# A change to a kernel

A Trainium2 kernel in raw Bass. Each change is traced through the code before it is run; then its result is given, and at the end why.

## The inputs

From the reference program:

~~~python
D_MODEL = 1024
BATCH = 1
SEQ = 1024
DEPTH = 2
N_META = 16
GRID_W = 64
EPS = 1e-6
N_FOURIER_GROUPS = 4
FOURIER_GROUP_DIM = 64
D_FOURIER = N_FOURIER_GROUPS * FOURIER_GROUP_DIM
N_Q_HEADS = 6
N_KV_HEADS = 2
HEAD_DIM = 128
Q_BLOCK = 128
ROPE_THETA = 10000.0
D_ATTN = N_Q_HEADS * HEAD_DIM
D_KV = N_KV_HEADS * HEAD_DIM
D_IN_AB = D_FOURIER + D_ATTN + 2 * D_KV
D_MIX_AB = D_FOURIER + D_ATTN
N_HGRN_HEADS = 8
HGRN_KEY_DIM = 128
HGRN_VAL_DIM = D_MODEL // N_HGRN_HEADS
D_HGRN_F = N_HGRN_HEADS * HGRN_KEY_DIM
D_HGRN_V = N_HGRN_HEADS * HGRN_VAL_DIM
D_IN_C = 3 * D_HGRN_F + 2 * D_HGRN_V
CHUNK = 64
D_FF = 4 * D_MODEL
N_EVEN = (DEPTH + 1) // 2
N_ODD = DEPTH // 2
kernel_name = 'hybrid_fourier_gqa_hgrn2_encoder'
_drawn_inputs = setup_inputs
def setup_inputs(seed: int = 0) -> dict:
    key = jax.random.key(seed)
    ks = jax.random.split(key, 16)
    nrm = lambda k, shape, fan_in: jax.random.normal(k, shape, jnp.float32) * (fan_in ** -0.5)
    gain = lambda k, shape: 1.0 + 0.02 * jax.random.normal(k, shape, jnp.float32)
    return {
        'x': jax.random.normal(ks[0], (BATCH, SEQ, D_MODEL), jnp.float32),
        'meta_tokens': jax.random.normal(ks[1], (N_META, D_MODEL), jnp.float32),
        'mix_norm_gain': gain(ks[2], (DEPTH, D_MODEL)),
        'ab_w_in': nrm(ks[3], (N_EVEN, D_MODEL, D_IN_AB), D_MODEL),
        'ab_q_gain': gain(ks[4], (N_EVEN, HEAD_DIM)),
        'ab_k_gain': gain(ks[5], (N_EVEN, HEAD_DIM)),
        'ab_w_out': nrm(ks[6], (N_EVEN, D_MIX_AB, D_MODEL), D_MIX_AB),
        'c_w_in': nrm(ks[7], (N_ODD, D_MODEL, D_IN_C), D_MODEL),
        'c_lb_logits': 0.5 * jax.random.normal(ks[8], (DEPTH, 2, D_HGRN_F), jnp.float32),
        'c_o_gain': gain(ks[9], (N_ODD, D_HGRN_V)),
        'c_w_out': nrm(ks[10], (N_ODD, D_HGRN_V, D_MODEL), D_HGRN_V),
        'mlp_norm_gain': gain(ks[11], (DEPTH, D_MODEL)),
        'mlp_w1': nrm(ks[12], (DEPTH, D_MODEL, D_FF), D_MODEL),
        'mlp_w2': nrm(ks[13], (DEPTH, D_FF, D_MODEL), D_FF),
        'final_norm_gain': gain(ks[14], (D_MODEL,)),
    }
def setup_inputs(seed=0):
    import zlib
    import numpy as np
    out = dict(_drawn_inputs(seed))
    spreads = {}
    factors = {'mix_norm_gain': 4.12,
     'ab_q_gain': 8.0,
     'ab_k_gain': 8.0,
     'c_lb_logits': 3.766,
     'c_o_gain': 22.396,
     'final_norm_gain': 8.235,
     'mlp_norm_gain': 5.954}
    for name, (base, spread) in spreads.items():
        noise = np.random.default_rng([zlib.crc32(name.encode()), seed]).standard_normal(out[name].shape)
        drawn = base * np.exp(spread * noise) if base else spread * noise
        out[name] = __import__('jax').numpy.asarray(drawn.astype(out[name].dtype))
    for name, factor in factors.items():
        out[name] = (out[name] * factor).astype(out[name].dtype)
    return out
~~~

## The kernel

This version passes the check below. Parts that the changes do not touch are left out, as marked.

~~~python
from contextlib import ExitStack
import numpy as np
import concourse.bass as bass
from concourse import mybir
F32 = mybir.dt.float32
F32R = mybir.dt.float32r
U8 = mybir.dt.uint8
ALU = mybir.AluOpType
ACT = mybir.ActivationFunctionType
AX = mybir.AxisListType
P = 128
D_MODEL = 1024
KT = D_MODEL // P
N_META = 16
SEQ = 1024
TOK = N_META + SEQ
CB = 348
T = 3 * CB
TT = T // 9
EPS = 1e-6
GRID_W = 64
NQ, NKV, HD = 6, 2, 128
GRP = NQ // NKV
D_FOURIER = 256
FG = 64
D_IN_AB = D_FOURIER + (NQ + 2 * NKV) * HD
HALF = TOK // 2
DN = 105
DM = 261
NH = 8
D_IN_C = 5 * D_MODEL
FF = 4 * D_MODEL
# ... lines 33 to 39 stand in the diff
def level_span(lv):
    m = LEVELS[lv - 1]
    return (0, TOK, m) if m < N_META else (N_META, SEQ, m)
ROUNDS = ((1, 2, 3, 4), (5, 6, 7, 8), (0,))
LEVELS = (1, 2, 4, 8, 16, 32, 64)
def encoder(nc, x, meta, mix_gain, ab_w_in, q_gain, k_gain, ab_w_out, c_w_in, lb_logits, o_gain,
            c_w_out, mlp_gain, w1, w2, final_gain, identity, cos_tab, sin_tab, dft_feat, dft_tok,
            masks, out):
    ctx = ExitStack()
    with ctx:
        base = 16512
        row = T * 4
        def at(name, shape, dt, offset):
            return nc.alloc_sbuf_tensor_at(name, shape, dt, offset=base + offset, align_bytes=4)
# ... lines 54 to 58 left out
        o_x = o_h + 8 * row
        xh = at("xh", [P, KT, T], F32R, o_x)
        xl = at("xl", [P, KT, T], F32R, o_x + 8 * row)
        o_d = o_x + 16 * row
        o_t = o_d + 16 * row
        tmp = at("tmp", [P, 2, T], F32, o_t)
        ssq = at("ssq", [P, T], F32, o_t + 2 * row)
        rms = at("rms", [P, T], F32, o_t + 3 * row)
        o_c = o_t + 4 * row
        ident = at("ident", [P, P], F32, o_c)
        ones = at("ones", [P, P], F32, o_c + 512)
        small = at("small", [P, SROWS], F32, o_c + 1024)
        lbt = at("lbt", [P, 2, 16], F32, o_c + 1024 + 328)
# ... lines 72 to 79 stand in the diff
        y = at("y", [P, 8, T], F32, o_d)
        vf = at("vf", [P, 2, T], F32, o_d + 8 * row)
        rot = at("rot", [P, T], F32, o_d + 10 * row)
        sint = at("sint", [P, T], F32, o_d + 11 * row)
        cost = at("cost", [P, T], F32, o_t + 2 * row)
        kh = at("kh", [P, 2, T], F32R, o_d + 12 * row)
        kl = at("kl", [P, 2, T], F32R, o_d + 14 * row)
        gf = at("gf", [P, 5, 512], F32, o_d + 13 * row)
# ... lines 88 to 100 stand in the diff
        al = at("al", [P, 2, CH, T], F32R, o_d + 8 * row)
        zf = at("zf", [P, 2, T], F32, o_d)
        zq = at("zq", [P, T], F32, o_d + 2 * row)
        zi = at("zi", [P, T], F32, o_d + 3 * row)
        kp = at("kp", [P, T], F32, o_d + 3 * row)
        qq = at("qq", [P, 2, T], F32, o_d + 4 * row)
        kk = at("kk", [P, 2, T], F32, o_d + 6 * row)
        fd = at("fd", [P, 2, T], F32, o_d + 8 * row)
        o_v = o_d + 10 * row
# ... lines 110 to 113 left out
        dgo = at("dgo", [P, T], F32, o_v + 9216 + row)
        oh = at("oh", [P, T], F32R, o_v + 9216)
        ol = at("ol", [P, T], F32R, o_v + 9216 + row)
# ... lines 117 to 119 left out
        stb = at("stb", [P, 8, P], F32, o_t + 2 * row)
        assert o_m + 1024 <= o_t
        mskf = at("mskf", [P, 8, P], F32, o_v + 9216)
        xo = at("xo", [P, KT, T], F32, o_d)
        ost = at("ost", [P, 8, 1024], F32, o_x)
        assert base + e_c <= 229344
        ps = ctx.enter_context(nc.psum_tensor("ps", [P, 8, 512], F32))
# ... lines 127 to 178 left out
        av_h = sem("v_high")
        av_l = sem("v_low")
        a_qh = sem("q_high")
        a_ql = sem("q_low")
        a_s = sem("scores_ready")
        a_nb = sem("exp_bias_ready")
        a_exp = sem("exp_done")
        a_p = sem("probs_ready")
        a_t = sem("probs_transposed")
        a_ph = sem("probs_high")
        a_pl = sem("probs_low")
        a_pv = sem("attn_ready")
        a_ev = sem("attn_copied")
# ... lines 192 to 238 left out
        OG, QG, KG, LB = 40, 48, 49, 50
        def pieces(a):
            return a.rearrange("p (a b) -> p a b", b=CB)
        def outp(s):
            return ps[:, 3 * s:3 * s + 3, 0:CB]
        def hg_unit(hd, j):
            return U_HG + 9 + (hd - 1) * 6 + j
        def hg_out(hd, j):
# ... lines 247 to 252 stand in the diff
            nc.sync.dma_start(ident[:], identity).then_inc(s_const, 16)
            small_rows = ((mix_gain, 0, 16), (mlp_gain, 16, 16), (final_gain, 32, 8), (o_gain, 40, 8),
                          (q_gain, 48, 1), (k_gain, 49, 1), (lb_logits, 50, 32))
            for src, r0, n in small_rows:
                nc.sync.dma_start(srow[r0:r0 + n, :], src).then_inc(s_rows, 16)
            nc.sync.dma_start(xst[0:N_META, 0, :], meta).then_inc(s_x[0], 16)
            for i in range(1, 9):
                nc.sync.dma_start(xst[:, i, :], x_rows[(i - 1) * P:i * P, :]).then_inc(s_x[i], 16)
            def load(unit, slot, dst, src, first=False):
                if not first:
                    sp.wait_ge(w_split, unit - 1)
                    nc.sync.sem_inc(c_sp, 1)
                nc.sync.dma_start(dst(raw[:, slot, :]), src).then_inc(w_land[slot], 16)
# ... lines 266 to 269 left out
            def flat(a):
                return a
            v_in = ab_w_in.rearrange("(k p) n -> p k n", p=P)
            for j, col in enumerate(AB_COLS):
                load(U_MIX0 + j, j % 2, k8, v_in[:, :, col * P:(col + 1) * P], first=j < 2)
# ... lines 275 to 283 left out
            def mlp(layer, u0):
                v1 = w1[layer].rearrange("(k p) n -> p k n", p=P)
                v2 = w2[layer].rearrange("(c k p) n -> p c k n", p=P, k=CH)
                def up(c, u):
                    for j in range(CH):
                        load(u + j, j % 2, k8, v1[:, :, bass.ds(c * (CH * P) + j * P, P)])
                def down(c, u):
                    for j in range(CH):
                        load(u + j, j % 2, k4, v2[:, c, :, j * 2 * P:(j + 1) * 2 * P] if isinstance(c, int)
                             else v2[:, bass.ds(c, 1), :, j * 2 * P:(j + 1) * 2 * P].rearrange("p o k n -> p (o k) n"))
                up(0, u0)
                with sp.Fori(0, 3) as i:
# ... lines 296 to 304 left out
            def head_in(unit, slot, section, hd):
                load(unit, slot, k8, v_c[:, :, section, bass.ds(hd * P, P)])
            def head_out(unit, slot, hd):
                load(unit, slot, flat, c_w_out[bass.ds(hd * P, P), :])
# ... lines 309 to 315 left out
            def head_loads(hd):
                u = hg_unit(hd, 0)
                for j, (section, of) in enumerate(((1, 1), (2, 1), (0, 1), (None, -1), (3, 1), (4, 0))):
                    if section is None:
# ... lines 320 to 335 left out
        def _(pool):
            one = ones[:, 0:1].to_broadcast([P, 1024])
            def split(unit, slot, n_slot, first=False):
# ... lines 339 to 341 left out
                nc.gpsimd.tensor_tensor(wsp[:, slot, 0, :], raw[:, slot, :], one, ALU.mult).then_inc(w_high, 1)
                pool.wait_ge(w_high, unit + 1)
                nc.gpsimd.tensor_tensor(wsp[:, slot, 1, :], raw[:, slot, :], wsp[:, slot, 0, :], ALU.subtract).then_inc(w_split, 1)
            pool.wait_ge(v_init, 1)
            for u in range(2):
                split(u, u % 2, 16, first=True)
            with pool.Fori(1, (U_MLP1 + 64) // 2) as i:
# ... lines 349 to 351 left out
        def _(act):
            A = nc.scalar.activation
            for i in range(9):
                t0, n = in_block(i)
                act.wait_ge(t_rdy, 2 * i + 2)
                A(h[:, 4:8, t0:t0 + n], ps[:, (2 * i + 1) % 8, :].rearrange("p (k t) -> p k t", k=4)[:, :, 0:n], ACT.Copy).then_inc(t_act, 1)
            def finish(n, k, split=True):
# ... lines 359 to 362 left out
                if split:
                    A(xh[:, k, :], h[:, k, :], ACT.Copy, scale=small[:, NORM_COL[n] + k:NORM_COL[n] + k + 1]).then_inc(n_hi, 1)
                if k >= 3:
                    act.wait_ge(n_ssq, 7 * n + k - 2)
                A(ssq[:] if k == 0 else tmp[:, k % 2, :], h[:, k, :], ACT.Square).then_inc(n_sq, 1)
            def norm(n):
                act.wait_ge(n_sum, n + 1)
                A(stat[0:TT, 0, :], ps[0:TT, 6, 0:9], ACT.Sqrt, bias=eps[0:TT, :], scale=1.0 / D_MODEL).then_inc(n_sd, 1)
                for c in range(3):
                    act.wait_ge(n_bc, 3 * n + c + 1)
                    A(rms[:, c * CB:(c + 1) * CB], ps[:, (7, 6, 7)[c], 0:CB], ACT.Copy).then_inc(n_rc, 1)
            act.wait_ge(g_lb, 3)
            A(lbt[:, :, :], lbt[:, :, :], ACT.Exp).then_inc(g_lba, 1)
# ... lines 376 to 379 left out
            for j in range(5):
                rows = min(DN, HALF + 1 - j * DN)
                act.wait_ge(f_s1, j + 1)
                A(gf[0:rows, j, :], ps[0:rows, j, :], ACT.Copy).then_inc(f_g, 1)
            for ft in range(2):
                act.wait_ge(f_ab, ft + 1)
                for hm in range(2):
                    ins = A(bsin[:, ft, hm, :], ps[:, ((7, 0), (3, 4))[ft][hm], 0:DM], ACT.Copy)
                    ins.then_inc(f_b, 1)
            for jj in range(8):
# ... lines 390 to 394 left out
                A(y[:, 5, :], tmp[:, jj % 2, :], ACT.Square).then_inc(r_sq, 1)
                if jj < 2:
                    if jj == 1:
                        act.wait_ge(r_k, 1)
                    for c in range(3):
                        act.wait_ge(r_kp, 3 * jj + c + 1)
                        A(y[:, 4, c * CB:(c + 1) * CB], ps[:, (6, 7, 6)[c], 0:CB], ACT.Sqrt, bias=eps[:, :], scale=1.0 / HD).then_inc(r_kq, 1)
                    act.wait_ge(r_k, jj + 1)
                    A(kh[:, jj, :], tmp[:, jj % 2, :], ACT.Copy).then_inc(r_kh, 1)
            act.wait_ge(r_ss, 6)
            A(qsc[0:TT, :, :], ps[0:TT, 7, 0:96].rearrange("p (h c) -> p h c", c=16)[:, :, 0:9], ACT.Sqrt,
              bias=eps[0:TT, :], scale=1.0 / HD).then_inc(r_qr, 1)
            for g in range(5):
# ... lines 408 to 442 stand in the diff
            norm(1)
            def hidden(e, l, c0, j):
                act.wait_ge(z_free, e + (j + 1))
                A(tmp[:, j % 2, :], tmp[:, j % 2, :], ACT.Square).then_inc(l_s, 1)
                act.wait_ge(l_s, l + (j + 1))
                A(ah[:, c0, j, :], tmp[:, j % 2, :], ACT.Copy).then_inc(l_h, 1)
            def mlp(layer, e0, n_next, split):
                l0 = 32 * layer
                for j in range(CH):
                    hidden(e0, l0, 0, j)
                with act.Fori(0, 3) as i:
# ... lines 454 to 462 left out
            def gates(hd):
                for d in range(2):
                    A(zf[:, d, 0:TOK], zf[:, d, 0:TOK], ACT.Sigmoid).then_inc(h_sg, 1)
                A(zq[:, 0:TOK], zq[:, 0:TOK], ACT.Silu).then_inc(h_sg, 1)
            def o_copy(hd):
                for r, group in enumerate(ROUNDS):
# ... lines 469 to 471 left out
                    A(tmp[:, 0, t0:t0 + n], ps[:, 6 + r % 2, 0:n], ACT.Copy).then_inc(h_oe, 1)
                act.wait_ge(h_oe, 3 * hd + 3)
                A(sqo[:], tmp[:, 0, :], ACT.Square).then_inc(h_osq, 1)
            def o_norm(hd):
                act.wait_ge(h_os, hd + 1)
                A(stat[0:TT, 0, :], ps[0:TT, 7, 0:9], ACT.Sqrt, bias=eps[0:TT, :], scale=1.0 / P).then_inc(h_sd, 1)
                A(tmp[:, 1, :], tmp[:, 1, :], ACT.Silu).then_inc(h_gt, 1)
                act.wait_ge(h_og, hd + 1)
                A(oh[:], tmp[:, 0, :], ACT.Copy).then_inc(h_oh, 1)
            def v_copy(hd):
                for r, group in enumerate(ROUNDS):
                    c0, n, rows = group[0], len(group), in_block(group[0])[1]
                    act.wait_ge(h_vt, 3 * hd + (r + 1))
                    A(vt[0:rows, c0:c0 + n, :], ps[0:rows, 6 + r % 2, 0:n * P].rearrange("p (a b) -> p a b", b=P), ACT.Copy).then_inc(h_ve, 1)
            def pair_keys(hd, lv):
# ... lines 487 to 491 left out
                for s in range(2):
                    src, dst = (a.rearrange("p (b s j) -> p b s j", s=2, j=m)[:, :, s, :] for a in (kk[:, s, t0:t0 + n], kp[:, t0:t0 + n]))
                    ins = A(dst, src, ACT.Copy)
                ins.then_inc(h_kh, 1)
            def state_parts(hd):
                for r in range(4):
# ... lines 498 to 500 left out
                    if r == 0:
                        A(kt[0:N_META, 0, 0, :], bank[0:N_META, 0, :], ACT.Copy)
                        A(kt[:, 0, 1:4, :], bank[:, 1:4, :], ACT.Copy).then_inc(h_ke, 1)
                    else:
                        A(kt[:, d, c0:c0 + 4, :], bank, ACT.Copy).then_inc(h_ke, 1)
                for r in range(4):
                    act.wait_ge(h_ds, 4 * hd + (r + 1))
                    bank = ps[:, 6 + r % 2, :].rearrange("p (a b) -> p a b", b=P)
                    dst = (st[:, 0:4, :], st[:, 4:8, :], stb[:, 0:4, :], stb[:, 4:8, :])[r]
                    A(dst, bank, ACT.Copy).then_inc(h_de, 1)
# ... lines 511 to 530 left out
            for i in range(8):
                act.wait_ge(e_t, 8 + i + 1)
                A(ost[:, i, 512:1024], ps[:, (8 + i) % 8, :], ACT.Copy).then_inc(e_a, 1)
        @block.vector
        def _(dve):
            V = nc.vector
            steps = [0]
            def done(ins, loop=None):
                steps[0] += 1
                ins.then_inc(chain, 1)
                dve.wait_ge(chain, steps[0] if loop is None else loop + steps[0])
# ... lines 542 to 556 left out
            V.tensor_tensor(a0, l0, stat2, ALU.subtract).then_inc(g_lb, 1)
            V.tensor_tensor(a1, l1, stat2, ALU.subtract).then_inc(g_lb, 1)
# ... lines 559 to 563 left out
            def finish(n, k, split=True):
                if split:
                    dve.wait_ge(n_hi, 8 * n + k + 1)
                    V.scalar_tensor_tensor(xl[:, k, :], h[:, k, :], small[:, NORM_COL[n] + k:NORM_COL[n] + k + 1], xh[:, k, :],
                                           ALU.mult, ALU.subtract).then_inc(n_lo, 1)
# ... lines 569 to 573 left out
            def norm(n):
                dve.wait_ge(n_sd, n + 1)
                V.reciprocal(stat[0:TT, 1, :], stat[0:TT, 0, :]).then_inc(n_rs, 1)
                dve.wait_ge(n_rs, n + 1)
                for i in range(9):
                    ins = V.tensor_scalar(tmp[0:TT, 0, i * TT:(i + 1) * TT], ident[0:TT, 0:TT], stat[0:TT, 1, i:i + 1], None, ALU.mult)
# ... lines 580 to 586 left out
            for ft in range(2):
                dve.wait_ge(z_ready, ft + 1)
                V.tensor_tensor(pieces(y[:, 6 + ft, :]), outp(ft), pieces(rms[:]), ALU.mult).then_inc(z_free, 1)
            dve.wait_ge(z_free, 2)
            for ft in range(2):
                u = y[:, 6 + ft, :]
                mirror = u[:, TOK - 1:HALF:-1]
# ... lines 594 to 596 left out
                ins = V.tensor_tensor(fold[:, ft, 1, 1:HALF], u[:, 1:HALF], mirror, ALU.subtract)
            ins.then_inc(f_fold, 1)
            for j in range(2):
                dve.wait_ge(z_ready, 3 + j)
                V.tensor_tensor(pieces(vf[:, j, :]), outp(j), pieces(rms[:]), ALU.mult).then_inc(z_free, 1)
            for ft in range(2):
                dve.wait_ge(f_b, 2 * ft + 2)
                for hm in range(2):
                    c = ps[:, ((5, 6), (1, 2))[ft][hm], :]
                    s = bsin[:, ft, hm, :]
                    m0, n = hm * DM, DM - hm
                    V.tensor_tensor(y[:, 6 + ft, m0:m0 + n], c[:, 0:n], s[:, 0:n], ALU.subtract)
                    lo = 1 - hm
                    hi = n - hm
                    first = TOK - m0 - lo
                    ins = V.tensor_tensor(y[:, 6 + ft, first:first - (hi - lo):-1], c[:, lo:hi], s[:, lo:hi], ALU.add)
                V.memset(y[:, 6 + ft, TOK:T], 0.0).then_inc(f_y, 1)
            dve.wait_ge(s_cos, 16)
            dve.wait_ge(s_tab, 96)
            for jj in range(8):
# ... lines 617 to 622 left out
                V.tensor_tensor(pieces(t), outp(e % 2), pieces(rms[:]), ALU.mult).then_inc(z_free, 1)
                dve.wait_ge(z_free, e + 1)
                V.scalar_tensor_tensor(rot[0:64, :], t[64:P, :], gain[64:P, :], sint[64:P, :], ALU.mult, ALU.mult)
                done(V.scalar_tensor_tensor(rot[64:P, :], t[0:64, :], gain[0:64, :], sint[0:64, :], ALU.mult, ALU.mult))
                dve.wait_ge(r_sq, jj + 1)
                done(V.scalar_tensor_tensor(t, t, gain, cost[:], ALU.mult, ALU.mult))
                if jj < 2:
                    done(V.tensor_tensor(t, t, rot[:], ALU.add))
                    dve.wait_ge(r_kq, 3 * jj + 3)
                    done(V.reciprocal(y[:, 4, :], y[:, 4, :]))
                    V.tensor_tensor(t, t, y[:, 4, :], ALU.mult).then_inc(r_k, 1)
                    dve.wait_ge(r_k, jj + 1)
                    dve.wait_ge(r_kh, jj + 1)
                    V.tensor_tensor(kl[:, jj, :], t, kh[:, jj, :], ALU.subtract).then_inc(r_kl, 1)
                else:
                    if jj == 7:
                        dve.wait_ge(r_ss, 6)
# ... lines 640 to 695 stand in the diff
                return V.tensor_tensor(pieces(h[:, k, :]), pieces(h[:, k, :]), outp(s), ALU.add).then_inc(z_free, 1)
            for k in range(KT):
                add(E_OUT0 + k, k % 2, k)
                finish(1, k)
            norm(1)
            def relu(e, s, l, j):
                dve.wait_ge(z_ready, e + 1)
                if not isinstance(l, int) or l + j >= 2:
                    dve.wait_ge(l_l, l + (j - 1))
                V.scalar_tensor_tensor(pieces(tmp[:, j % 2, :]), outp(s), 0.0, pieces(rms[:]), ALU.max, ALU.mult).then_inc(z_free, 1)
            def hid_low(l, c0, j):
                dve.wait_ge(l_h, l + (j + 1))
                V.tensor_tensor(al[:, c0, j, :], tmp[:, j % 2, :], ah[:, c0, j, :], ALU.subtract).then_inc(l_l, 1)
# ... lines 709 to 717 left out
            def mlp(layer, e0, n_next, split):
                l0 = 32 * layer
                up(e0, l0, 0)
                with dve.Fori(0, 3) as i:
# ... lines 722 to 731 left out
            def store(dst, e, s, count=1):
                dve.wait_ge(z_ready, e + 1)
                V.tensor_tensor(pieces(dst), outp(s), pieces(rms[:]), ALU.mult).then_inc(z_free, count)
            for j, dst in enumerate((zf[:, 0, :], zf[:, 1, :], zq[:], zi[:])):
                store(dst, E_HG + j, j % 2)
# ... lines 737 to 739 left out
            def states(hd, loop):
                dve.wait_ge(h_de, 4 * hd + 4)
                for c in range(1, 8):
                    b = 8 - c
                    V.scalar_tensor_tensor(st[:, c, :], st[:, c - 1, :], fd[:, 0, in_block(c)[0]:in_block(c)[0] + 1], st[:, c, :], ALU.mult, ALU.add)
                    ins = V.scalar_tensor_tensor(stb[:, b - 1, :], stb[:, b, :], fd[:, 1, in_block(b)[0]:in_block(b)[0] + 1], stb[:, b - 1, :],
                                                 ALU.mult, ALU.add)
                    if c < 7:
                        done(ins, loop)
                ins.then_inc(h_ch, 1)
            def transform(hd, prev, loop):
# ... lines 751 to 753 left out
                for d in range(2):
                    ins = V.tensor_scalar(fd[:, d, 0:TOK], zf[:, d, 0:TOK], lbt[:, 1, bass.ds(hd + 8 * d, 1)], lbt[:, 0, bass.ds(hd + 8 * d, 1)],
                                          ALU.mult, ALU.add)
                done(ins, loop)
                if prev:
                    dve.wait_ge(h_o, 3 * hd)
                done(V.tensor_scalar(kk[:, 0, 0:TOK], fd[:, 0, 0:TOK], -1.0, 1.0, ALU.mult, ALU.add), loop)
                done(V.tensor_scalar(kk[:, 1, 0:TOK], fd[:, 1, 0:TOK], -1.0, 1.0, ALU.mult, ALU.add), loop)
                V.tensor_tensor(zf[:, 1, 0:TOK], kk[:, 0, 0:TOK], kk[:, 1, 0:TOK], ALU.add)
                V.tensor_tensor(qq[:, 0, 0:TOK], zq[:, 0:TOK], fd[:, 1, 0:TOK], ALU.mult)
                V.tensor_tensor(qq[:, 1, 0:TOK], zq[:, 0:TOK], fd[:, 0, 0:TOK], ALU.mult).then_inc(h_tr, 1)
# ... lines 765 to 775 left out
            def update(hd, lv):
# ... lines 777 to 786 left out
                V.tensor_tensor(kb2, kb2, total(fd[:, 1, :], 0), ALU.mult).then_inc(h_uk, 1)
                V.tensor_tensor(qf2, qf2, total(fd[:, 0, :], 0), ALU.mult)
                V.tensor_tensor(qb1, qb1, total(fd[:, 1, :], 1), ALU.mult).then_inc(h_uq, 1)
                dve.wait_ge(h_uq, 7 * hd + lv)
                tot = fd[:, :, t0:t0 + n].rearrange("p d (b s j) -> p d b s j", s=2, j=m)
                V.tensor_tensor(tot[:, :, :, 0, 0], tot[:, :, :, 0, 0], tot[:, :, :, 1, 0], ALU.mult).then_inc(h_up, 1)
                dve.wait_ge(h_up, 7 * hd + lv)
            def o_diag(hd):
                dve.wait_ge(h_sd, hd + 1)
                V.reciprocal(stat[0:TT, 1, :], stat[0:TT, 0, :]).then_inc(h_rs, 1)
# ... lines 797 to 800 left out
            def o_scale(hd, loop):
# ... lines 802 to 809 left out
                V.tensor_tensor(t, t, tmp[:, 1, :], ALU.mult).then_inc(h_og, 1)
                dve.wait_ge(h_oh, hd + 1)
                V.tensor_tensor(ol[:], t, oh[:], ALU.subtract).then_inc(h_ol, 1)
# ... lines 813 to 858 left out
            first = steps[0]
# ... lines 860 to 873 left out
            for k in range(KT):
                V.scalar_tensor_tensor(xo[:, k, :], h[:, k, :], small[:, NORM_COL[4] + k:NORM_COL[4] + k + 1], rms[:], ALU.mult, ALU.mult).then_inc(e_x, 1)
# ... lines 876 to 879 left out
        def _(pe):
            M = nc.tensor.matmul
# ... lines 882 to 894 left out
            nc.tensor.transpose(ps[:, 3, 0:SROWS], srow[0:SROWS, :], ident[0:SROWS, 0:SROWS]).then_inc(g_rdy, 1)
# ... lines 896 to 929 left out
            def sums(src, bank):
                for i in range(9):
                    ins = M(ps[0:TT, bank, i:i + 1], src[:, i * TT:(i + 1) * TT], ones[:, 0:1], start=True, stop=True)
# ... lines 933 to 936 left out
            def norm_bcast(n):
                pe.wait_ge(n_dg, n + 1)
                for c in range(3):
                    if c == 2:
                        pe.wait_ge(n_rc, 3 * n + 1)
                    M(ps[:, (7, 6, 7)[c], 0:CB], ones[0:TT, :], tmp[0:TT, 0, c * CB:(c + 1) * CB], start=True, stop=True).then_inc(n_bc, 1)
# ... lines 943 to 950 left out
            for j in range(5):
                n = min(DN, HALF + 1 - j * DN)
                for ft in range(2):
                    for cs in range(2):
                        ins = M(ps[0:n, j, (2 * ft + cs) * P:(2 * ft + cs + 1) * P], fold[:, ft, cs, j * DN:j * DN + n],
# ... lines 956 to 958 left out
            for ft in range(2):
                for cs in range(2):
                    for hm in range(2):
                        bank = (((5, 6), (7, 0)), ((1, 2), (3, 4)))[ft][cs][hm]
                        for j in range(5):
                            n = min(DN, HALF + 1 - j * DN)
                            ins = M(ps[:, bank, 0:DM], gf[0:n, j, (2 * ft + cs) * P:(2 * ft + cs + 1) * P],
                                    tabs[0:n, cs, j, hm * DM:(hm + 1) * DM], start=(j == 0), stop=(j == 4))
                ins.then_inc(f_ab, 1)
            def k_sums(jj):
                pe.wait_ge(r_sq, jj + 1)
                for c in range(3):
                    if 3 * jj + c >= 2:
                        pe.wait_ge(r_kq, (1, 0, 1)[c] + 3 * jj if c == 2 else 3 * jj)
                    M(ps[:, (6, 7, 6)[c], 0:CB], ones[:], y[:, 5, c * CB:(c + 1) * CB], start=True, stop=True).then_inc(r_kp, 1)
            def q_sums(jj):
                pe.wait_ge(r_sq, jj + 1)
                pe.wait_ge(r_kq, 6)
                for i in range(9):
                    c = (jj - 2) * 16 + i
                    ins = M(ps[0:TT, 7, c:c + 1], y[:, 5, i * TT:(i + 1) * TT], ones[:, 0:1], start=True, stop=True)
# ... lines 980 to 983 left out
                if jj:
                    (k_sums if jj <= 2 else q_sums)(jj - 1)
            q_sums(7)
            pe.wait_ge(z_free, 12)
            for idx in range(18):
                ins = nc.tensor.transpose(ps[0:TT, idx // 4, (idx % 4) * P:(idx % 4 + 1) * P], vf[:, idx // 9, (idx % 9) * TT:(idx % 9 + 1) * TT], ident[:])
                if idx % 4 == 3 or idx == 17:
                    ins.then_inc(av_t, 1)
# ... lines 992 to 1036 stand in the diff
            def up(u, e, c0, ready=None, n=None):
                for j in range(CH):
                    unit(u + j, j % 2, e + j, j % 2, hx, lx, ready if j == 0 else None,
                         gap=[lambda: norm_bcast(n)] if (n and j == 1) else None)
                    if n and j == 0:
                        norm_sum(n)
            def down(u, e, l, c0):
                pe.wait_ge(l_l, l + CH)
                for j in range(CH):
# ... lines 1046 to 1052 left out
            def mlp(layer, u0, e0, n):
                l0 = 32 * layer
                up(u0, e0, 0, x_ready(n), n)
                with pe.Fori(0, 3) as i:
# ... lines 1057 to 1063 left out
            def o_products(hd):
                pe.wait_ge(h_ch, hd + 1)
                for r, group in enumerate(ROUNDS):
                    pe.wait_ge(h_oe if r == 2 else h_de, (3 * hd + 1) if r == 2 else 4 * hd + 4)
                    for a, c in enumerate(group):
                        t0, n = in_block(c)
                        dst = ps[:, 6 + r % 2, a * P:a * P + n]
# ... lines 1071 to 1075 left out
                        for b, (left, right) in enumerate(parts):
                            ins = M(dst, left, right, start=(b == 0), stop=(b == len(parts) - 1))
# ... lines 1078 to 1081 left out
            def o_bcast(hd):
                pe.wait_ge(h_dg, hd + 1)
                for c in range(3):
                    if c == 2:
                        pe.wait_ge(h_bm, 3 * hd + 1)
                    M(ps[:, 6 + c % 2, 0:CB], ones[0:TT, :], dgo[0:TT, c * CB:(c + 1) * CB], start=True, stop=True).then_inc(h_bc, 1)
            def v_turn(hd, prev):
                if prev:
                    pe.wait_ge(h_bm, 3 * hd)
                for r, group in enumerate(ROUNDS):
                    if r == 2:
                        pe.wait_ge(h_ve, 3 * hd + 1)
                    for a, c in enumerate(group):
                        t0, n = in_block(c)
                        ins = nc.tensor.transpose(ps[0:n, 6 + r % 2, a * P:(a + 1) * P], zi[:, t0:t0 + n], ident[:])
# ... lines 1097 to 1216 left out
def shape_constants():
# ... lines 1218 to 1221 left out
    row, col = (pos // GRID_W).astype(f4), (pos % GRID_W).astype(f4)
# ... lines 1223 to 1263 left out
~~~

## The check

Each version is built for the chip and then run in the instruction-level simulator with its race detector on. The run must end, and the outputs must be finite and agree with the reference within bounds. A version can fail by a data race, a semaphore race, a deadlock, NaN or inf, wrong values, a read of memory that it has not written, or a refusal by the build. The simulator fills memory that was never written with NaN and refuses most reads of bytes that still belong to an earlier tile.

## Change 1, to the kernel above

~~~diff
--- before.py
+++ after.py
@@ -33,7 +33,8 @@
 CH = 4
 NCH = FF // (CH * P)
 SROWS = 82
-SB = 260
+NG = NKV * 9
+MASKED = -1e30
 SLOTS = (6, 7, 0, 1, 2, 3, 4, 5)
 def in_block(chunk):
     return (0, N_META) if chunk == 0 else (N_META + (chunk - 1) * P, P)
@@ -72,8 +73,9 @@
         eps = at("eps", [P, 1], F32, o_c + 1024 + 328 + 128)
         stat = at("stat", [P, 2, 9], F32, o_c + 1484)
         qsc = at("qsc", [P, NQ, 9], F32, o_c + 1484 + 72)
-        amax = at("amax", [P, 6], F32, o_c + 1484 + 72 + 216)
-        e_c = o_c + 1484 + 72 + 216 + 24
+        nqsc = at("nqsc", [P, NQ, 9], F32, o_c + 1484 + 72 + 216)
+        amax = at("amax", [P, 8], F32, o_c + 1484 + 72 + 432)
+        e_c = o_c + 1484 + 72 + 432 + 32
         xst = at("xst", [P, 9, 1024], F32, o_x)
         srow = at("srow", [P, P], F32, o_d + 15 * row)
         tabs = at("tabs", [P, 2, 5, 2 * DM], F32, o_d)
@@ -88,13 +90,13 @@
         fold = at("fold", [P, 2, 2, HALF + 1], F32, o_t)
         bsin = at("bsin", [P, 2, 2, DM], F32, o_t)
         dftf = at("dftf", [P, 256], F32, o_d + 12 * row)
-        qh = at("qh", [P, T], F32R, o_d + 8 * row)
-        ql = at("ql", [P, T], F32R, o_d + 9 * row)
         vth = at("vth", [P, 18, P], F32R, o_x)
-        vtl = at("vtl", [P, 18, P], F32R, o_x + 9216)
-        pth = at("pth", [P, 9, CB], F32R, o_x + 18432)
-        ptl = at("ptl", [P, 9, CB], F32R, o_x + 18432 + 12544)
-        prob = at("prob", [P, 2, T], F32, o_x + 18432 + 25088)
+        pth = at("pth", [P, 2, 9, CB], F32R, o_x + 9216)
+        ptl = at("ptl", [P, 2, 9, CB], F32R, o_x + 9216 + 25088)
+        prob = (at("prob0", [P, T], F32, o_x + 9216 + 50176), at("prob1", [P, T], F32, o_t + 9216))
+        qh = at("qh", [P, 2, CB], F32R, o_x + 9216 + 50176 + row)
+        vtl = at("vtl", [P, 18, P], F32R, o_t)
+        ql = at("ql", [P, 2, CB], F32R, o_t + 9216 + row)
         mh = at("mh", [P, 8, T], F32R, o_d + 8 * row)
         ml = at("ml", [P, 8, T], F32R, o_d)
         ah = at("ah", [P, 2, CH, T], F32R, o_d)
@@ -247,6 +249,20 @@
             return E_HG + 10 + (hd - 1) * 14 + j
         def paired(t, t0, n, m):
             return bass.AP(tensor=t[:].tensor, offset=t0, ap=[[2 * T, P], [2 * m, n // (2 * m)], [T + m, 2], [1, m]])
+        yf = y[:, 0:NQ, :].rearrange("p a t -> p (a t)")
+        def group_col(b, kv):
+            return b * CB + kv * (GRP * T)
+        def scale_of(table, b, s):
+            flat = table[0:TT, :, :].rearrange("p a b -> p (a b)")
+            return flat[:, bass.ds(b * 3 + ((s // 3) * GRP * 9 + s % 3), 1)]
+        def begun(b, s, lag):
+            return not isinstance(b, int) or b * 6 + s >= lag
+        def drained(b, s, lag):
+            return isinstance(b, int) and b * 6 + s - lag >= 3 * NG
+        def tile_cols(t, s):
+            return t[0:TT, (s // 3) % 2, :, (s % 3) * TT:(s % 3 + 1) * TT]
+        def turned(r):
+            return ps[0:TT, 3 + r, 0:3 * TT].rearrange("p (a b) -> p a b", b=TT)
         @block.sync
         def _(sp):
             x_rows = x[0]
@@ -408,35 +424,38 @@
                 n = min(4, 18 - 4 * g)
                 act.wait_ge(av_t, g + 1)
                 A(vth[0:TT, 4 * g:4 * g + n, :], ps[0:TT, g, 0:n * P].rearrange("p (a b) -> p a b", b=P), ACT.Copy).then_inc(av_h, 1)
-            def attend(hd, hh, kv):
-                n0 = hh * 9 + kv * 27
-                if not (kv == 0 and isinstance(hh, int)):
-                    act.wait_ge(a_s, n0)
-                A(qh[:], y[:, bass.ds(hd, 1), :].rearrange("p o t -> p (o t)"), ACT.Copy).then_inc(a_qh, 1)
-                for i in range(9):
-                    act.wait_ge(a_nb, n0 + (i + 1))
-                    if i == 0:
-                        act.wait_ge(a_t, n0)
-                    else:
-                        act.wait_ge(a_t, n0 + (i - 1))
-                    A(prob[0:TT, i % 2, 0:TOK].rearrange("p (a b) -> p a b", b=SB), ps[0:TT, 0:4, 0:SB], ACT.Exp,
-                      bias=amax[0:TT, 2 * (i % 2) + 1:2 * (i % 2) + 2], scale=qsc[0:TT, bass.ds(hd, 1), i:i + 1].rearrange("p a b -> p (a b)"),
-                      accum_out=amax[0:TT, 4:5]).then_inc(a_exp, 1)
-                    if i:
-                        high(n0, i - 1)
-                high(n0, 8)
-            def high(n0, i):
-                act.wait_ge(a_t, n0 + (i + 1))
-                for b in range(3):
-                    ins = A(pth[0:TT, 3 * b:3 * b + 3, (i % 3) * TT:(i % 3 + 1) * TT], ps[0:TT, 4 + b, 0:3 * TT].rearrange("p (a b) -> p a b", b=TT), ACT.Copy)
-                ins.then_inc(a_ph, 1)
+            def q_high(b, gg):
+                A(qh[:, gg, :], yf[:, bass.ds(group_col(b, gg), CB)], ACT.Copy).then_inc(a_qh, 1)
+            def attend(b, s):
+                g = b * 6 + s
+                if not drained(b, s, 0):
+                    act.wait_ge(a_nb, g + 1)
+                    if begun(b, s, 2):
+                        act.wait_ge(a_t, b * 18 + (3 * s - 3))
+                    A(prob[s % 2][0:TT, :].rearrange("p (a b) -> p a b", b=CB), ps[0:TT, 0:3, 0:CB], ACT.Exp, bias=amax[0:TT, 4:5],
+                      scale=scale_of(qsc, b, s), accum_out=amax[0:TT, 5:6]).then_inc(a_exp, 1)
+                if begun(b, s, 1) and not drained(b, s, 1):
+                    dst = tile_cols(pth, s - 1)
+                    for r in range(3):
+                        act.wait_ge(a_t, b * 18 + (3 * s - 2 + r))
+                        A(dst[:, 3 * r:3 * r + 3, :], turned(r), ACT.Copy).then_inc(a_ph, 1)
+                if s in (2, 5) and begun(b, s, 8):
+                    act.wait_ge(a_pv, b * 2 + (s // 3 - 1))
+                    A(yf[:, bass.ds(group_col(b - 1, s // 3), CB)], ps[:, 6 + s // 3, 0:CB], ACT.Copy).then_inc(a_ev, 1)
+                if s in (1, 4) and not drained(b, s, 0):
+                    q_high(b + s // 4, 1 - s // 4)
             act.wait_ge(r_qs, 1)
-            for kv in range(2):
-                with act.Fori(0, 3) as hh:
-                    attend(hh + 3 * kv, hh, kv)
+            q_high(0, 0)
+            for s in range(6):
+                attend(0, s)
+            with act.Fori(1, 9) as b:
+                for s in range(6):
+                    attend(b, s)
+            for s in range(6):
+                attend(9, s)
             for k in range(8):
                 if k == 0:
-                    act.wait_ge(a_ev, 18)
+                    act.wait_ge(a_ev, NG)
                 A(mh[:, SLOTS[k], :], y[:, SLOTS[k], :], ACT.Copy).then_inc(m_h, 1)
             for k in range(KT):
                 finish(1, k)
@@ -640,56 +659,53 @@
                     V.tensor_tensor(y[:, jj - 2, :], t, rot[:], ALU.add).then_inc(r_q, 1)
             dve.wait_ge(r_qr, 1)
             done(V.reciprocal(qsc[0:TT, :, :], qsc[0:TT, :, :]))
+            V.tensor_scalar(nqsc[0:TT, :, :], qsc[0:TT, :, :], -(float(HD) ** -0.5), None, ALU.mult)
             V.tensor_scalar(qsc[0:TT, :, :], qsc[0:TT, :, :], float(HD) ** -0.5, None, ALU.mult).then_inc(r_qs, 1)
             dve.wait_ge(r_qs, 1)
-            V.memset(prob[:, :, TOK:T], 0.0)
             for g in range(5):
                 n = min(4, 18 - 4 * g)
                 dve.wait_ge(av_h, g + 1)
                 V.tensor_tensor(vtl[0:TT, 4 * g:4 * g + n, :], ps[0:TT, g, 0:n * P].rearrange("p (a b) -> p a b", b=P),
                                 vth[0:TT, 4 * g:4 * g + n, :], ALU.subtract).then_inc(av_l, 1)
-            def low(n0, i):
-                dve.wait_ge(a_ph, n0 + (i + 1))
-                for b in range(3):
-                    dst = ptl[0:TT, 3 * b:3 * b + 3, (i % 3) * TT:(i % 3 + 1) * TT]
-                    src = pth[0:TT, 3 * b:3 * b + 3, (i % 3) * TT:(i % 3 + 1) * TT]
-                    ins = V.tensor_tensor(dst, ps[0:TT, 4 + b, 0:3 * TT].rearrange("p (a b) -> p a b", b=TT), src, ALU.subtract)
-                ins.then_inc(a_pl, 1)
-            def out_copy(hd, m0, j):
-                dve.wait_ge(a_pv, m0 + (j + 1))
+            def q_low(b, gg):
+                dve.wait_ge(a_qh, b * 2 + (gg + 1))
                 nc.vector.sem_inc(c_dve, 1)
-                V.tensor_copy(y[:, bass.ds(hd, 1), j * CB:(j + 1) * CB].rearrange("p o t -> p (o t)"), ps[:, 7, 0:CB]).then_inc(a_ev, 1)
-            def attend(hd, hh, kv, loop):
-                n0 = hh * 9 + kv * 27
-                m0 = hh * 3 + kv * 9
-                dve.wait_ge(a_qh, hh + (3 * kv + 1))
-                dve.wait_ge(a_s, n0)
-                V.tensor_tensor(ql[:], y[:, bass.ds(hd, 1), :].rearrange("p o t -> p (o t)"), qh[:], ALU.subtract).then_inc(a_ql, 1)
-                dve.wait_ge(a_ql, hh + (3 * kv + 1))
-                for i in range(9):
-                    mx, nb = amax[0:TT, 2 * (i % 2):2 * (i % 2) + 1], amax[0:TT, 2 * (i % 2) + 1:2 * (i % 2) + 2]
-                    dve.wait_ge(a_s, n0 + (i + 1))
-                    done(V.tensor_reduce(mx, ps[0:TT, 0:4, 0:SB], AX.XY, ALU.max), loop)
-                    V.tensor_scalar(nb, mx, qsc[0:TT, bass.ds(hd, 1), i:i + 1].rearrange("p a b -> p (a b)"), -1.0, ALU.mult, ALU.mult).then_inc(a_nb, 1)
-                    dve.wait_ge(a_exp, n0 + (i + 1))
-                    done(V.reciprocal(amax[0:TT, 5:6], amax[0:TT, 4:5]), loop)
-                    V.tensor_scalar(prob[0:TT, i % 2, 0:TOK], prob[0:TT, i % 2, 0:TOK], amax[0:TT, 5:6], None, ALU.mult).then_inc(a_p, 1)
-                    if i:
-                        low(n0, i - 1)
-                    if i in (4, 7):
-                        out_copy(hd, m0, i // 3 - 1)
-                low(n0, 8)
-                out_copy(hd, m0, 2)
-            for kv in range(2):
-                first = steps[0]
-                with dve.Fori(0, 3) as hh:
-                    steps[0] = first
-                    attend(hh + 3 * kv, hh, kv, hh * 18)
-                steps[0] = first + 3 * 18
+                V.tensor_tensor(ql[:, gg, :], yf[:, bass.ds(group_col(b, gg), CB)], qh[:, gg, :], ALU.subtract).then_inc(a_ql, 1)
+            def attend(b, s, loop):
+                if not drained(b, s, 0):
+                    dve.wait_ge(a_s, b * 12 + (2 * s + 1))
+                    V.tensor_reduce(amax[0:TT, 2 * (s % 2):2 * (s % 2) + 1], ps[0:TT, 0:2, 0:CB], AX.XY, ALU.max)
+                    dve.wait_ge(a_s, b * 12 + (2 * s + 2))
+                    done(V.tensor_reduce(amax[0:TT, 2 * (s % 2) + 1:2 * (s % 2) + 2], ps[0:TT, 2, 0:CB], AX.X, ALU.max), loop)
+                    V.scalar_tensor_tensor(amax[0:TT, 4:5], amax[0:TT, 2 * (s % 2):2 * (s % 2) + 1], amax[0:TT, 2 * (s % 2) + 1:2 * (s % 2) + 2],
+                                           scale_of(nqsc, b, s), ALU.max, ALU.mult).then_inc(a_nb, 1)
+                if begun(b, s, 2) and not drained(b, s, 2):
+                    hi, lo = tile_cols(pth, s - 2), tile_cols(ptl, s - 2)
+                    for r in range(3):
+                        dve.wait_ge(a_ph, b * 18 + (3 * s - 5 + r))
+                        V.tensor_tensor(lo[:, 3 * r:3 * r + 3, :], turned(r), hi[:, 3 * r:3 * r + 3, :], ALU.subtract).then_inc(a_pl, 1)
+                if not drained(b, s, 0):
+                    dve.wait_ge(a_exp, b * 6 + (s + 1))
+                    done(V.reciprocal(amax[0:TT, 6:7], amax[0:TT, 5:6]), loop)
+                    V.tensor_scalar(prob[s % 2][0:TT, :], prob[s % 2][0:TT, :], amax[0:TT, 6:7], None, ALU.mult).then_inc(a_p, 1)
+                if s in (1, 4) and not drained(b, s, 0):
+                    q_low(b + s // 4, 1 - s // 4)
+            dve.wait_ge(av_l, 5)
+            V.memset(ps[0:TT, 2, CB - (T - TOK):CB], MASKED)
+            q_low(0, 0)
+            for s in range(6):
+                attend(0, s, None)
+            first = steps[0]
+            with dve.Fori(1, 9) as b:
+                for s in range(6):
+                    attend(b, s, b * 12 - 12)
+            steps[0] = first + 8 * 12
+            for s in range(6):
+                attend(9, s, None)
             for k in range(8):
                 dve.wait_ge(m_h, k + 1)
                 if k == 0:
-                    dve.wait_ge(a_ev, 18)
+                    dve.wait_ge(a_ev, NG)
                 V.tensor_tensor(ml[:, SLOTS[k], :], y[:, SLOTS[k], :], mh[:, SLOTS[k], :], ALU.subtract).then_inc(m_l, 1)
             def add(e, s, k):
                 dve.wait_ge(z_ready, e + 1)
@@ -992,45 +1008,52 @@
             pe.wait_ge(av_l, 5)
             pe.wait_ge(r_kl, 2)
             pe.wait_ge(r_qr, 1)
-            def attend(hh, kv):
-                n0 = hh * 9 + kv * 27
-                m0 = hh * 3 + kv * 9
-                def scores(i):
-                    pe.wait_ge(a_exp, n0 + i)
-                    for a, b, start, stop in ((qh, kh, True, False), (qh, kl, False, False), (ql, kh, False, True)):
-                        for c in range(4):
-                            ins = M(ps[0:TT, c, 0:SB], a[:, i * TT:(i + 1) * TT], b[:, kv, c * SB:(c + 1) * SB], start=start, stop=stop)
-                    ins.then_inc(a_s, 1)
-                def turn(i):
-                    pe.wait_ge(a_p, n0 + (i + 1))
-                    pe.wait_ge(a_pl, n0 + i)
-                    for j in range(9):
-                        ins = nc.tensor.transpose(ps[0:TT, 4 + j // 3, (j % 3) * TT:(j % 3 + 1) * TT], prob[0:TT, i % 2, j * TT:(j + 1) * TT], ident[0:TT, 0:TT])
-                    ins.then_inc(a_t, 1)
-                def values(j):
-                    pe.wait_ge(a_pl, n0 + (3 * j + 3))
-                    pe.wait_ge(a_ev, m0 + j)
-                    for c in range(9):
-                        for a, b in ((vth, pth), (vth, ptl), (vtl, pth)):
-                            ins = M(ps[:, 7, 0:CB], a[0:TT, kv * 9 + c, :], b[0:TT, c, :], start=(c == 0 and a is vth and b is pth),
-                                    stop=(c == 8 and a is vtl))
-                    ins.then_inc(a_pv, 1)
-                pe.wait_ge(a_ql, hh + (3 * kv + 1))
-                for i in range(9):
-                    scores(i)
-                    if i in (4, 7):
-                        values(i // 3 - 1)
-                    if i:
-                        turn(i - 1)
-                turn(8)
-                values(2)
-            for kv in range(2):
-                with pe.Fori(0, 3) as hh:
-                    attend(hh, kv)
+            def attend(b, s):
+                gg, i = s // 3, s % 3
+                if not drained(b, s, 0):
+                    if i == 0:
+                        pe.wait_ge(a_ql, b * 2 + (gg + 1))
+                    if begun(b, s, 1):
+                        pe.wait_ge(a_exp, b * 6 + s)
+                    for c in range(3):
+                        n = CB if c < 2 else CB - (T - TOK)
+                        for q, k in ((qh, kh), (qh, kl), (ql, kh)):
+                            ins = M(ps[0:TT, c, 0:n], q[:, gg, i * TT:(i + 1) * TT], k[:, gg, c * CB:c * CB + n],
+                                    start=(q is qh and k is kh), stop=(q is ql))
+                        if c:
+                            ins.then_inc(a_s, 1)
+                p = (s - 2) % 3
+                if begun(b, s, 5 + p) and not drained(b, s, 5 + p - 2):
+                    jg, jb = ((s - 5 - p) // 3) % 2, (s - 5 - p) // 6
+                    if p == 0:
+                        pe.wait_ge(a_pl, b * 18 + 3 * (s - 2))
+                        if begun(b, s, 5 + 6):
+                            pe.wait_ge(a_ev, (b + jb) * 2 + (jg - 1))
+                    for c in range(3 * p, 3 * p + 3):
+                        for v, w in ((vth, pth), (vth, ptl), (vtl, pth)):
+                            ins = M(ps[:, 6 + jg, 0:CB], v[0:TT, jg * 9 + c, :], w[0:TT, jg, c, :], start=(c == 0 and v is vth and w is pth),
+                                    stop=(c == 8 and v is vtl))
+                    if p == 2:
+                        ins.then_inc(a_pv, 1)
+                if begun(b, s, 1) and not drained(b, s, 1):
+                    pe.wait_ge(a_p, b * 6 + s)
+                    for r in range(3):
+                        if begun(b, s, 2):
+                            pe.wait_ge(a_pl, b * 18 + (3 * s - 5 + r))
+                        for j in range(3 * r, 3 * r + 3):
+                            ins = nc.tensor.transpose(ps[0:TT, 3 + r, (j % 3) * TT:(j % 3 + 1) * TT], prob[(s - 1) % 2][0:TT, j * TT:(j + 1) * TT], ident[0:TT, 0:TT])
+                        ins.then_inc(a_t, 1)
+            for s in range(6):
+                attend(0, s)
+            with pe.Fori(1, 9) as b:
+                for s in range(6):
+                    attend(b, s)
+            for s in range(6):
+                attend(9, s)
             def m_ready(k):
                 pe.wait_ge(m_h, k + 1)
                 pe.wait_ge(m_l, k + 1)
-            pe.wait_ge(a_ev, 18)
+            pe.wait_ge(a_ev, NG)
             for j in range(8):
                 unit(U_OUT0 + j, j % 2, E_OUT0 + j, j % 2, lambda k: mh[:, SLOTS[k], :], lambda k: ml[:, SLOTS[k], :],
                      m_ready if j == 0 else None)
~~~

### Trace

1. Hunks in order.
 - Constants: `SB` out, `NG = 18` and `MASKED` in.
 - Tables: `nqsc` new, `amax` 8 wide, `e_c` moved.
 - SBUF: `pth`/`ptl` get two slots, `prob` becomes two tensors, `qh`/`ql` shrink to `[P, 2, CB]`; `vtl`, `prob1` and `ql` go to `o_t`.
 - Helpers: `yf`, `group_col`, `scale_of`, `begun`, `drained`, `tile_cols`, `turned`.
 - ACT: `attend(b, s)` over 10 × 6 steps, now also writing outputs and `a_ev`.
 - DVE: `nqsc`, a PSUM memset, split max, `low` in thirds, `q_low`.
 - PE: scores in banks 0-2, transposes in 3-5, values in 6-7.

2. Space. row = 4176. From `o_x`: `vth` to 9216; `pth` is 25056 bytes in a 25088 slot; `ptl` from 34304 to 59360; `prob0` 59392-63568; `qh` 63568-66352, below 16 rows = 66816. From `o_t`: `vtl` to 9216, `prob1` to 13392, `ql` to 16176, below 16704. The constants grow by 224 bytes: `nqsc` 216 and `amax` 8. The start of `o_h` is left out, so the total cannot be formed.

3. Do the moved tensors tread on live data? `vtl` covers `tmp`; `prob1` and `ql` cover `cost` and `rms`. The last DVE reads of `rms`, `cost` and `t` lie in the `jj` loop. ACT's Square of `tmp` is awaited by `dve.wait_ge(r_sq, jj + 1)`, and its `kh` copy by `r_kh`. DVE writes `vtl` after that; ACT writes `prob1` only after `act.wait_ge(r_qs, 1)`. `qh` and `prob0` cover the tail of `xl`, whose last matmul precedes the `z_ready` DVE waited for. Later, `norm(1)` rebuilds `rms`, and `finish` follows the out units. No live bytes are lost.

4. Indices. `GRP * T` = 3132 = 9 × 348, so `group_col(b, kv)` covers exactly three heads per kv. `scale_of` takes b*3 + 27*kv + s%3: for b=8, s=5 that is 53, the last of 54. Group (8,1) ends at 2784 + 3132 + 348 = 6264, the end of `yf`. At b=8, s=4, `q_high(9, 0)` runs once too often: columns 3132-3480, inside `yf`, already replaced by an output at b=1. No score consumes that `qh`. `q_low(9, 0)` waits `a_qh` 19, which that extra copy supplies. Harmless.

5. Masking. Is bank 2, columns 344-347, correctly filled? `V.memset(ps[0:TT, 2, CB - (T - TOK):CB], MASKED)` runs after `av_l` 5, so the V-transposes there have been read. PE's first score waits `a_ql` 1, on a later instruction of the strict-FIFO VectorE. Score matmuls write columns 0-343. `start` on them clears the bits of the whole bank, yet the Trainium skill's PSUM page says that bits, not data, are cleared, so -1e30 stays for all 54 tiles. The dtype is fp32, a legal VectorE PSUM write. Exp gives 0 there, replacing the removed memset of `prob`'s pad; even a pad query's scale near 88 keeps -1e30 × scale finite.

6. Score counts. Per tile, `a_s` rises twice (c=1, c=2). DVE waits 2s+1, reduces banks 0-1 while PE fills bank 2, then 2s+2. The second reduce's `done` also covers the first. The STT forms max × `nqsc` = -scale × max, the exp bias. `nqsc` is written before the in-place `qsc`, and `r_qs` follows both. PE refills banks 0-2 only after `a_exp` b*6+s. `amax` column 4 is rewritten only after DVE's own `a_exp` wait; column 5 is rewritten by an exp that waits `a_nb` issued after the reciprocal.

7. Transposes, tile s-1 at PE step s. `a_p` b*6+s means tile s-1 is normalised. Before third r, `a_pl` 3s-5+r: tile s-2's third r gives 3(s-2)+r+1, the same number. ACT waits `a_t` 3s-2+r, tile s-1's r-th increment. DVE waits `a_ph` 3s-5+r for tile s-2. Exp at s waits `a_t` 3s-3, so tile s-2, the previous user of `prob[s % 2]`, has been turned. At b=1, s=0: `a_pl` 13+r, tile 4. At b=9, s=0: `a_p` 54, `a_t` 160+r. Every third has its own bank, so ACT, DVE and PE stay apart.

8. Values. At s=5, p=0, jg=0, jb=0: group (b,0) in bank 6; at s=0 and 1, jg=0, jb=-1: group (b-1,0) in bank 6. At s=2,3,4, jg=1, jb=-1: group (b-1,1) in bank 7. The `a_pl` wait at s=5 is b*18+9, three whole tiles; at s=2 it is b*18, six tiles per earlier b. At b=9, s=2 it is 162 = 54 × 3. `drained(9, 5, 3)` holds, so no nineteenth group starts. ACT copies at s=2 with `a_pv` 2b-1 and at s=5 with 2b. Bank 6 refill at s=5 waits `a_ev` 2b-1, group (b-1,0); bank 7 at s=2 waits 2b-2, group (b-2,1). The final `a_ev` is 18 = `NG`.

9. Can a new group's `pth` overwrite chunks still being read? Tile (b,0) enters slot 0 at ACT step 1, while group (b-1,0) is in p=2 at PE step 1. PE issues those values before the transposes whose `a_t` ACT waits for, and the Trainium skill's TensorE page has matmuls complete in program order. `ptl` follows `a_ph`. Slot 1 at step 4 is the same. This suspicion closes.

10. `qh` reuse. Slot 1 is rewritten at (b,1) after `a_nb` of that step, which follows PE's score (b,1) and hence (b-1,5). Slot 0 at (b,4) follows scores (b,2). DVE writes `ql` behind the same `a_s` waits. An output overwrites `yf` columns only after `a_pv`, which lies behind `a_ql`, so its query has been split.

11. Deadlock? PE step s: scores (need `a_exp` s-1), values (need DVE step s-1), turn (needs `a_p` from s-1 and DVE's low of s-2). DVE step s does its max, then low(s-2) from ACT step s-1, then waits `a_exp` s. ACT does exp s before waiting for turn s-1. PE does scores before its turn, so DVE gets `a_s` first. At s=2 ACT waits `a_pv` from PE step 1. No cycle.

12. `chain`: two `done`s per step, 12 per b. With b=1 the offset is 0, with b=8 it is 84; afterwards `first + 96`. `attend(9)` makes none. The count agrees. In the changed code `c_dve` now rises 19 times rather than 18; no printed line waits on it.

13. Operands: widths 348 and 344 fit one bank; the values group stays open across other matmuls, but those use other banks, so their `start` cannot clear its bits. GpSimd touches no PSUM.

14. Afterwards, `mh` covers `kh`/`kl` only after `a_ev` 18, and `ml` is formed per slot from `y`. The out units reuse banks 0-5 behind PE's `a_ev` wait. No fault was found. The riskiest new access is the rewrite of a `pth` slot in the step that finishes its old values; `act.wait_ge(a_t, b * 18 + (3 * s - 2 + r))` closes it. The forecast is a pass, with the space total and unseen users of `c_dve` as remaining doubt.

Verdict before the run: it passes the check (chance of passing: 85 in 100).

### Result

The version passed the check.

## Why change 1 passed

A near version failed with a data race:

~~~text
RaceCondition: Single-core race (core 0)
WRITE(ps) without proper synchronization with prior op READ(ps) which is DVE instruction #119, but this WRITE is only synchronized with DVE instructions through #116.
Prior Instruction I-1961 : DVE TensorTensor wait:S[v_high]>=3 out=[dt.float32r@vtl_86_set+1024:[[2304, 116], [1, 512]]] in=[dt.float32@ps_set+1024:[[4096, 116], [1, 512]], dt.float32r@vth_80_set+1024:[[2304, 116], [1, 512]]] op=AluOpType.subtract  update:S[v_low]++1
Current Instruction I-1966 : DVE Memset out=[dt.float32@ps_set+1368:[[4096, 116], [1, 4]]] mode=Const constant=4048155338 
~~~

From that version to this one:

~~~diff
--- before.py
+++ after.py
@@ -691,4 +691,5 @@
                 if s in (1, 4) and not drained(b, s, 0):
                     q_low(b + s // 4, 1 - s // 4)
+            dve.wait_ge(av_l, 5)
             V.memset(ps[0:TT, 2, CB - (T - TOK):CB], MASKED)
             q_low(0, 0)
~~~

The place most easily broken is the mask write, `V.memset(ps[0:TT, 2, CB - (T - TOK):CB], MASKED)`, into PSUM bank 2, columns 344 to 347. Just before it, the loop over `g in range(5)` reads bank g when it forms `vtl`; at g = 2 it reads all 512 columns of bank 2, so the memset overwrites bytes that read covers. Both instructions sit on the Vector engine, but issue order alone did not count as ordering this pair.

The added `dve.wait_ge(av_l, 5)` keeps it right: each of the five subtracts raises `av_l` by one, so the wait passes only when all five have completed, the g = 2 read among them.

The near version lacks that line. Its message names exactly this pair: I-1961, a TensorTensor reading `ps_set+1024` for 512 columns, and I-1966, the Memset at `ps_set+1368`, which is 2 × 512 + 344. The memset was synchronized only through DVE instruction #116, while the read is #119. The deciding rule, that this same-engine write after a read needs a semaphore, comes from the message. The Vector engine page states the hazard only for a read after a write.

After the memset, scores write bank 2 only in columns 0 to 343, and a `start` matmul clears bits, not data, so the mask lasts.

On a chip. No chip run of this version is shown, and a pass in the simulator leaves that open.

The trace in hindsight. The forecast was right. Step 5 decided it: it takes up the mask write and names `av_l` 5 as what lets the bank 2 reads finish first, the line whose absence fails the near version. Step 14 ranks the `pth` slot as the riskiest access; that one closes too, on `a_t`. Step 11 is true but incomplete where it says "At s=2 ACT waits `a_pv` from PE step 1." It leaves out s = 5, where `a_pv` b*2 is met by group (b-1,1), finished at PE step 4, still earlier, so no cycle. Steps 2 and 12 left the space total and unseen users of `c_dve` open; the pass settles both for build and simulator.

To carry over. When a change adds a Vector engine write over PSUM columns that an earlier Vector instruction reads, look for a wait that shows that reader complete, or an explicit drain; queue order alone was reported as a race here.
